# A change to a kernel

A Trainium2 kernel in raw Bass. Each change is traced through the code before it is run; then its result is given, and at the end why.

## The inputs

From the reference program:

~~~python
D_MODEL = 2048
BATCH = 1
SEQ = 256
DEPTH = 1
N_MEM = 256
EPS = 1e-6
CONV_WIDTH = D_MODEL
CONV_K = 31
GLA_HEADS = 4
GLA_DK = D_MODEL // 2
GLA_DV = D_MODEL
GLA_DKH = GLA_DK // GLA_HEADS
GLA_DVH = GLA_DV // GLA_HEADS
GLA_RANK = 16
GLA_TAU = 16.0
CHUNK = 64
MEM_HEADS = 4
MEM_HD = 128
MEM_WIDTH = MEM_HEADS * MEM_HD
N_BRANCH = 3
SPLIT_SIZES = [
    CONV_WIDTH,
    CONV_WIDTH,
    CONV_WIDTH,
    GLA_DK,
    GLA_DK,
    GLA_DV,
    GLA_DV,
    GLA_RANK,
    MEM_WIDTH,
    MEM_WIDTH,
    N_BRANCH * D_MODEL,
]
SPLITS = [int(s) for s in np.cumsum(SPLIT_SIZES)[:-1]]
D_IN = int(sum(SPLIT_SIZES))
_first_inputs = first_inputs
_narrow_inputs = first_inputs
N_HEADS = 16
HEAD_DIM = 128
N_KV_HEADS = 4
KV_REP = N_HEADS // N_KV_HEADS
D_ATTN = N_HEADS * HEAD_DIM
D_KV = N_KV_HEADS * HEAD_DIM
IDX_HEADS = 8
IDX_DIM = 64
TOPK_MAX = 256
Q_BLOCK = 128
SGU_CHUNK = 128
SGU_GROUPS = 16
D_SGU = D_MODEL
SGU_GROUP_DIM = D_SGU // SGU_GROUPS
D_FF = 4 * D_MODEL
def setup_inputs(seed=0):
    out = dict(first_inputs(seed))
    for name, value in second_inputs(seed + 1).items():
        if name != "x":
            out[name + "_2"] = value
    for name, value in third_inputs(seed + 2).items():
        if name != "x":
            out[name + "_3"] = value
    return out
def setup_inputs(seed=0):
    import zlib
    import numpy as np
    out = dict(_drawn_inputs(seed))
    spreads = {}
    factors = {}
    for name, (base, spread) in spreads.items():
        noise = np.random.default_rng([zlib.crc32(name.encode()), seed]).standard_normal(out[name].shape)
        drawn = base * np.exp(spread * noise) if base else spread * noise
        out[name] = __import__('jax').numpy.asarray(drawn.astype(out[name].dtype))
    for name, factor in factors.items():
        out[name] = (out[name] * factor).astype(out[name].dtype)
    return out
~~~

## The kernel

This version passes the check below. Parts that the changes do not touch are left out, as marked.

~~~python
from contextlib import ExitStack
import numpy as np
import concourse.bass as bass
from concourse import mybir
F32 = mybir.dt.float32
F32R = mybir.dt.float32r
ACT = mybir.ActivationFunctionType
ALU = mybir.AluOpType
AX = mybir.AxisListType
P = 128
T = 256
TT = T // P
D = 2048
DC = D // P
EPS = 1e-6
GLA_HEADS, GLA_LEVELS = 4, 7
# ... lines 17 to 22 left out
    def add(name, units, kc=DC, cols=256):
# ... lines 24 to 33 left out
        for part, c in FF_ORDER:
# ... lines 35 to 50 left out
    _n += _c
NVEC = _n
class Stage:
# ... lines 54 to 59 stand in the diff
    split_by = {}
    gains = []
def by_quarter(end, groups):
    return [end - groups + -(-(q + 1) * groups // 4) for q in range(4)]
def build(nc, ins, out, blocks):
    plan = stream_plan(blocks)
    units = [(name, u, kc, cols) for name, n, kc, cols in plan for u in range(n)]
    with ExitStack() as ctx:
        def sb(name, shape):
            return ctx.enter_context(nc.sbuf_tensor(name, shape, F32))
        def sem(name):
            return ctx.enter_context(nc.semaphore(name))
        def twin(name, shape):
            at = -(-nc.sbuf_base // 32) * 32
            return sb(name, shape), nc.alloc_sbuf_tensor_at(name + "_r", shape, F32R, offset=at)
# ... lines 75 to 81 stand in the diff
        vecs = sb("vecs", [P, NVEC])
        ones = sb("ones", [P, P])
        ident = sb("ident", [P, P])
        stat = sb("stat", [P, 4, T])
        small = sb("small", [P, 64])
        psg = ctx.enter_context(nc.psum_tensor("ps_gemm", [P, 4, 512], F32))
        psa = ctx.enter_context(nc.psum_tensor("ps_aux", [P, 4, 512], F32))
# ... lines 89 to 95 stand in the diff
        hi_used = sem("w_hi_used")
        quarters_done = sem("quarters_done")
        split_in = sem("split_in")
        split_hi = sem("split_hi")
        split_done = sem("split_done")
# ... lines 101 to 106 stand in the diff
        gains_in = sem("gains_in")
        st = Stage()
        st.gains, st.split_by = [], {}
        flow = []
        tables_at = -(-nc.sbuf_base // 32) * 32
        class Tables:
            def __init__(s):
                s.at = tables_at
            def sb(s, name, shape):
                at, s.at = s.at, s.at + -(-4 * int(np.prod(shape[1:])) // 32) * 32
                return nc.alloc_sbuf_tensor_at(name, shape, F32, offset=at)
        class stage:
            def __init__(s):
                s.programs = {}
# ... lines 121 to 163 left out
        def prefetch(sp, g0, n):
            g, end = g0 + 2, min(g0 + n + 2, len(units))
            while g < end:
# ... lines 167 to 170 left out
                if pairs >= 2:
                    u0 = units[g][1]
                    with sp.Fori(0, pairs, 1) as i:
                        for j in range(2):
                            for h in range(2):
                                sp.wait_ge(quarters_done, 8 * i + (4 * (g + j) + 2 * h - 6))
# ... lines 177 to 179 left out
                for _ in range(run):
                    for h in range(2):
                        sp.wait_ge(quarters_done, 4 * g + 2 * h - 6)
# ... lines 183 to 187 left out
        def round_weights(act, i2, g, q):
            slot, part, size, n = quarter_of(g, q)
            act.wait_ge(w_ready[slot], 8 * i2 + 16 * (g // 2 + 1))
            if n >= 2:
                act.wait_ge(hi_used, 4 * i2 + (n - 1))
                act.wait_ge(lo_ready, 4 * i2 + (n - 1))
            nc.scalar.activation(w_hi[q % 2][:, 0:size], ring[slot][:, part], ACT.Copy).then_inc(hi_ready, 1)
        def rest_of_weights(dve, i2, g, q):
# ... lines 196 to 228 stand in the diff
                    pe.wait_ge(bank_free, i2 + (g0 + j + 1))
                for q in quarters:
                    ring_slot, part, _, n = quarter_of(g0 + j, q)
                    whi, wlo = w_hi[q % 2], ring_lo[ring_slot][:, part]
                    def sweep(passes, first, last):
                        for c in range(TT if natural else cols // cw):
                            bank = psg[:, 2 * slot + c, :]
                            for k in range(kc // 4):
                                kk = q * (kc // 4) + k
                                for m, (w, r) in enumerate(passes):
                                    start = first and q == 0 and k == 0 and m == 0
                                    stop = last and q == 3 and k == kc // 4 - 1
                                    if natural:
                                        mm = nc.tensor.matmul(bank[:, 0:cols], r[:, kk, c * P:(c + 1) * P],
                                                              w[:, k * cols:(k + 1) * cols], start=start, stop=stop)
                                    else:
# ... lines 245 to 263 stand in the diff
                st.unit += s.n
                s.rhs, s.kind, s.dst, s.src, s.bias, s.scale, s.natural, s.at = rhs, kind, dst, src, bias, scale, natural, at
                s.after, s.rows, s.step = after, rows, step
                s.before = before
# ... lines 268 to 273 stand in the diff
                s.split0 = st.splits
                s.fresh = by_quarter(*st.split_by[after if type(after) is str else "last"]) if after else None
                if feeds and len(feeds[2]) == 2:
                    st.gains.append(feeds[2])
                if split or feeds:
                    st.splits += s.n
                    st.split_by[name] = st.split_by["last"] = (st.splits, s.n)
                s.sums, s.sq0, s.added0 = sums, norm_base[0], st.added
                if sums is not None:
                    st.added += s.n + 1
                    norm_base[0] += s.n
                    norm_base[1] += 1
                if kind not in ACT_ONLY + DVE_ONLY:
                    st.gated += s.n
                if kind in ("silu_mul", "gate_add", "mul_add", "relu2"):
                    st.mids += s.n
# ... lines 290 to 303 stand in the diff
                    assert looped % 2 == 0
                    with pe.Fori(peeled // 2, s.n // 2, 1) as i:
# ... lines 306 to 315 left out
            def feed_gain(s, c):
                return small[:, bass.ds(c, 1)] if len(s.feeds[2]) == 2 else vec(s.feeds[2][0], c)
            def chunks(s, buf, i2, j):
# ... lines 319 to 325 stand in the diff
                if s.natural:
                    d = s.dst[:, :, bass.ds(i2 * 256 + (j * 256 + s.at), 256)]
                elif s.kind not in ("copy_small", "copy_twice"):
                    d = s.chunks(s.dst, i2, j)
                else:
# ... lines 331 to 349 stand in the diff
            def dve_unit(s, dve, u):
# ... lines 351 to 359 stand in the diff
                    nc.scalar.activation(s.chunks(s.split[0], i2, j), s.chunks(s.dst, i2, j), ACT.Copy).then_inc(split_hi, 1)
                if s.feeds:
                    act.wait_ge(bank_free, i2 + (s.g0 + j + 3))
                    for c in range(2):
                        x, hi = (b[:, bass.ds(2 * i2 + (2 * j + c), 1), :].rearrange("p a t -> p (a t)") for b in (s.dst, s.feeds[0]))
                        a = nc.scalar.activation(hi, x, ACT.Identity, scale=s.feed_gain(2 * i2 + (2 * j + c)))
                    a.then_inc(split_hi, 1)
                if s.sums is not None:
                    act.wait_ge(bank_free, i2 + (s.g0 + j + 3))
                    nc.scalar.activation(s.chunks(s.sums, i2, j), s.chunks(s.dst, i2, j), ACT.Square).then_inc(sq_ready, 1)
            def dve_split(s, dve, i2, j):
                if s.split:
                    dve.wait_ge(split_hi, i2 + (s.split0 + j + 1))
                    hi, lo = (s.chunks(x, i2, j) for x in s.split)
                    nc.vector.tensor_tensor(lo, s.chunks(s.dst, i2, j), hi.bitcast(F32), ALU.subtract).then_inc(split_done, 1)
                if s.feeds:
                    dve.wait_ge(split_hi, i2 + (s.split0 + j + 1))
                    for c in range(2):
                        x, hi, lo = (b[:, bass.ds(2 * i2 + (2 * j + c), 1), :].rearrange("p a t -> p (a t)") for b in (s.dst, *s.feeds[0:2]))
                        a = nc.vector.scalar_tensor_tensor(out=lo, in0=x, scalar=s.feed_gain(2 * i2 + (2 * j + c)), in1=hi.bitcast(F32), op0=ALU.mult, op1=ALU.subtract)
                    a.then_inc(split_done, 1)
                if s.sums is not None:
                    total = stat[:, 0:2, :]
                    dve.wait_ge(sq_ready, i2 + (s.sq0 + j + 1))
                    dve.wait_ge(squares_added, i2 + (s.added0 + j + 1))
                    if s.gain:
                        for c in range(2):
                            k = 2 * i2 + (2 * j + c)
                            nc.vector.scalar_tensor_tensor(out=stat[:, 2 + c, :], in0=s.sums[:, bass.ds(k, 1), :].rearrange("p a t -> p (a t)"),
# ... lines 389 to 398 stand in the diff
                    nc.scalar.activation(d, ps, ACT.Copy, scale=s.scale).then_inc(bank_free, 1)
                    return
                if s.kind == "copy_small":
                    nc.scalar.activation(s.dst, psg[0:s.dst.shape[0], 2 * slot, 0:T], ACT.Copy).then_inc(bank_free, 1)
                    return
                if s.kind == "copy_twice":
# ... lines 405 to 407 left out
                    a.then_inc(bank_free, 1)
                    return
                if s.kind in ("sig", "bias"):
                    for c in range(2):
                        o = s.dst[:, bass.ds(2 * i2 + (2 * j + c + s.at), 1), :].rearrange("p a t -> p (a t)")
                        a = nc.scalar.activation(o, ps[:, c, :], ACT.Sigmoid if s.kind == "sig" else ACT.Identity,
                                                 bias=vec(s.bias[0], 2 * i2 + (2 * j + c + s.bias[1])) if s.bias else 0.0)
                    a.then_inc(bank_free, 1)
# ... lines 416 to 418 left out
                act.wait_ge(bank_free, i2 + (s.g0 + j + 1))
                if s.kind in ("gate_set", "gate_add") and s.bias:
                    for c in range(2):
                        a = nc.scalar.activation(tmp[slot][:, c, :], ps[:, c, :], ACT.Sigmoid,
                                                 bias=vec(s.bias[0], 2 * i2 + (2 * j + c + s.bias[1])))
# ... lines 424 to 427 left out
            def dve(s, dve):
                if s.feeds and len(s.feeds[2]) == 2:
                    g, h = (vecs[:, VEC_AT[x]:VEC_AT[x] + DC] for x in s.feeds[2])
                    nc.vector.tensor_tensor(small[:, 0:DC], g, h, ALU.mult).then_inc(gains_in, 1)
                    dve.wait_ge(gains_in, st.gains.index(s.feeds[2]) + 1)
                if s.sums is not None:
                    if s.gain:
                        g = vecs[:, VEC_AT[s.gain]:VEC_AT[s.gain] + DC]
                        nc.vector.tensor_tensor(small[:, 40:40 + DC], g, g, ALU.mult)
                        nc.vector.memset(stat[:, 2:4, :], 0.0)
# ... lines 438 to 459 stand in the diff
                                                           in1=o, op0=ALU.add, op1=ALU.mult)
# ... lines 461 to 467 stand in the diff
                    return
                if s.written:
# ... lines 470 to 472 left out
                if s.kind == "sig_mul":
                    last = nc.vector.tensor_tensor(d, t, d, ALU.mult)
                elif s.kind == "silu":
                    last = nc.vector.tensor_tensor(d, ps, t, ALU.mult)
                elif s.kind == "relu2":
                    nc.vector.tensor_tensor(tmp2[slot][:, :, :], t, t, ALU.mult).then_inc(dve_mid, 1)
                    dve.wait_ge(dve_mid, i2 + (s.mid0 + j + 1))
                    last = nc.vector.tensor_tensor(d, tmp2[slot][:, :, :], by_token(2), ALU.mult)
                elif s.kind == "gate_set":
                    last = nc.vector.tensor_tensor(d, t, s.src[:, bass.ds(2 * i2 + 2 * j, 2), :], ALU.mult)
                else:
# ... lines 484 to 489 left out
                    last = nc.vector.tensor_tensor(d, tmp2[slot][:, :, :], d,
# ... lines 491 to 493 left out
            def __init__(s, *args, dve_body=None, loads=(), pre=None, dve_pre=None, loads_after=None, sp_first=None, ahead=None):
                s.sp_first, s.ahead = sp_first, ahead
                s.prods = [Prod(*a[0], **a[1]) for a in args]
                s.dve_body, s.loads, s.pre, s.dve_pre = dve_body, loads, pre, dve_pre
                s.loads_after = loads_after
                if loads:
                    (s.loaded,) = stage_sems("loaded")
# ... lines 501 to 543 left out
        def products(*args, **kw):
            run = Run(*args, **kw)
            with stage() as block:
                @block.sync
                def _(sp):
                    run.sp(sp)
                @block.tensor
                def _(pe):
                    run.pe(pe)
                @block.scalar
                def _(act):
                    run.act(act)
                @block.vector
                def _(dve):
                    run.dve(dve)
            return run
        class Split:
            def __init__(s, groups, make, raw, hi, lo):
                s.groups, s.make, s.raw, s.hi, s.lo = groups, make, raw, hi, lo
                s.made0, s.split0 = st.made, st.splits
                st.made += groups
                st.splits += groups
                st.split_by["last"] = (st.splits, groups)
# ... lines 567 to 577 left out
        def G(*a, **k):
            return (a, k)
# ... lines 580 to 599 left out
        def rms(dve, link, sums, roots, n, ps=None, out=None):
# ... lines 601 to 609 left out
        def make_split(src, dst, n, gain, split, pick=lambda c: stat[:, 3, :]):
# ... lines 611 to 736 left out
        def first_product(lead, then, gain, src, split, sums, factors, opening=None, mid=None, loads=(), dve_body=None):
# ... lines 738 to 750 left out
                (spilled,) = stage_sems("spilled")
# ... lines 752 to 847 left out
            def __init__(s, x, squares, split, gain):
                s.x, s.squares, s.split, s.gain = x, squares, split, gain
                s.x_in = stage_sems(*[f"x_in{q}" for q in range(4)])
                s.vecs_in, s.consts = stage_sems("vecs_in", "consts_in")
                st.splits += 4
                st.split_by["last"] = (st.splits, 4)
                norm_base[0] += 4
# ... lines 855 to 891 left out
        def last_norm(src, gain, dst, add=None, add_in=None):
# ... lines 893 to 1070 left out
        S = arena
        H = pair(1, 0)
        state = {"x": ins["x_t"]}
        def enter(gain, then, **kw):
            split = (arena_r[1], arena_r[0])
            (name, _, _), lead = then[0][0], dict(then[0][1])
            if st.unit == 0:
                opening = Opening(S[0], S[7], (arena_r[4], arena_r[8]), gain)
                first = G(name, pair(4, 8), "scaled", after=True, **lead)
                return first_product(first, then[1:], gain, S[0], split, None, lambda c: vcol(gain, c), opening=opening, **kw)
            src, gain1, feeds, sums = state["left"]
            spill = nc.dram_tensor(f"residual_{gain}", (P, DC, T), F32, kind="Internal").ap()
            state["x"] = spill
            first = G(name, pair(*feeds), "scaled", after=True, **lead)
            return first_product(first, then[1:], gain, src, split, sums, lambda c: small[:, c:c + 1], mid=(spill, S[8], gain1), **kw)
        def block_1(own):
# ... lines 1087 to 1090 left out
            U, CV = S[3], S[5]
# ... lines 1092 to 1106 left out
            def first_taps(dve, prods):
                (conv_b,) = prods
                dve.wait_ge(bank_free, conv_b.g0 + 2)
                for u in range(2):
                    conv_b.dve_unit(dve, u)
                dve.wait_ge(bank_free, conv_b.g0 + 2 + 2)
# ... lines 1113 to 1118 left out
            def other_taps(dve, prods):
                g0, rounds = prods[0].g0, DC // 4 - 1
                dve.wait_ge(bank_free, g0 + 2)
                n = 4 * sum(p.n for p in prods) // rounds
                with dve.Fori(0, rounds, 1) as r:
# ... lines 1124 to 1130 stand in the diff
                              G("gla_v", H, "copy", dst=Vn, natural=True), G("gate0", H, "sig", dst=Y, bias=("b_gate", 0)), dve_body=other_taps,
                              loads=(("level_masks", masks[:, :, :]), ("w_alpha2", wal2)))
            quarter = lambda buf: (lambda q: buf[:, 4 * q:4 * q + 4, :])
            gated = Split(4, lambda dve, q: nc.vector.tensor_tensor(quarter(CV)(q), quarter(CV)(q), quarter(U)(q), ALU.mult),
# ... lines 1135 to 1150 stand in the diff
                return mm
# ... lines 1152 to 1162 stand in the diff
            B, LA = S[4], S[3]
            def z_pe(pe):
                pe.wait_ge(tables.loaded, 32)
                pe.wait_ge(bank_free, alpha.g0 + 3)
                for c in range(8):
                    mm = nc.tensor.matmul(psa[:, c // 2, (c % 2) * T:(c % 2 + 1) * T], wal2[:, c * P:(c + 1) * P],
                                          alpha_t, start=True, stop=True)
                mm.then_inc(z_done, 1)
            def z_act(act, n):
# ... lines 1172 to 1174 left out
                if n == 13:
                    act.wait_ge(z_log, 1)
                    nc.scalar.activation(LA[:, 8:16, :], LA[:, 0:8, :], ACT.Ln, bias=1.0).then_inc(z_log, 1)
# ... lines 1178 to 1198 left out
                    v.tensor_tensor_scan(B[:, c, :], LA[:, c, :], LA[:, c, :], 0.0, ALU.add, ALU.bypass).then_inc(decays_in, 1)
            return z_pe, z_act, z_dve
        def gla_output(O, CV, M, o_used, top_done):
# ... lines 1202 to 1208 stand in the diff
            n = 4
            mean = psa[:, 0:2, :].rearrange("p b (k t) -> p (b k) t", k=2)
            with stage() as block:
# ... lines 1212 to 1331 left out
        def gated_linear_attention(QK, Vn, masks, stt, tables, decays_in):
# ... lines 1333 to 1342 left out
            with stage() as block:
# ... lines 1344 to 1454 left out
                def _(pe):
# ... lines 1456 to 1459 left out
                    for h in range(GLA_HEADS):
# ... lines 1461 to 1485 left out
                        for c in range(4):
                            if c > 1:
                                pe.wait_ge(o_used, 4 * h + c - 1)
                            col, bank = (4 * h + c) * P, psa[:, 1 + 2 * (c % 2), :]
                            nc.tensor.matmul(bank[:, 0:T], Vn[:, 0, col:col + P], stt[:, 0, :], start=True, stop=False)
                            nc.tensor.matmul(bank[:, P:T], Vn[:, 1, col:col + P], stt[:, 1, P:T], start=False, stop=True).then_inc(o_done, 1)
# ... lines 1492 to 1500 left out
        def rwkv(own):
            sb = own.sb
            RK, VD, LW, AA = S[2], S[3], S[4], S[5]
            spill_g = nc.dram_tensor("gate_rwkv_spill", (P, DC, T), F32, kind="Internal").ap()
            blk = sb("head_ones", [P, P])
            masks64 = sb("chunk_masks", [P, 2, 2, CH])
# ... lines 1507 to 1513 stand in the diff
            TS, KK, W2 = S[8], VD[:, 8:16, :], S[7][0:96, :, :].rearrange("p c t -> p (c t)")
            side = Prod("gate_rwkv", H, "sig", dst=S[6])
            steps, tanh_in, tanh_out, low_done, low_used, kk_in, kk_squared, kk_sums, kk_root = stage_sems(
# ... lines 1517 to 1519 left out
            with stage() as block:
                @block.sync
                def _(sp):
                    side.sp(sp)
                    for q in range(4):
                        sp.wait_ge(bank_free, side.g0 + 2 * q + 4)
# ... lines 1526 to 2201 left out
        def mla(own):
            QA, QN, RO = S[2], S[5], S[6]
# ... lines 2204 to 2209 left out
            def rotated(dve, prods):
# ... lines 2211 to 2230 left out
                dve.wait_ge(bank_free, q_nope.g0 + 2)
# ... lines 2232 to 2240 left out
            def qk(h, ps):
                half = slice(64 * (h % 2), 64 * (h % 2) + 64)
                for t in range(TT):
                    tk = slice(t * P, (t + 1) * P)
                    terms = [(QN[:, h, tk], QN[:, 8 + h, :]), (RO[half, h // 2, tk], QA[half, 8, :])]
                    for n, (left, right) in enumerate(terms if t == 0 else terms[::-1]):
                        mm = nc.tensor.matmul(ps[:, t * T:(t + 1) * T], left, right, start=n == 0, stop=n == 1)
                return mm
# ... lines 2249 to 2258 stand in the diff
        def block_2(own):
            tri = own.sb("causal_t", [P, P])
            w_out = sparse_attention(own, tri)
            X = S[6]
            steps = []
# ... lines 2264 to 2273 stand in the diff
        def feed_forward(w_out, steps):
            _, b_sums, _, _, _, _ = norm_base
# ... lines 2276 to 2323 left out
        def sparse_attention(own, tri):
            sb = own.sb
            Q, KI, V4 = S[2], S[3], S[3]
            wi = sb("index_weights", [P, TT, IH])
            onehot = flat(S[7][0:RB], 8, 10)
            rel = sb("rel_bias_sb", [RB, NH])
            exch = sb("exchange", [P, P])
# ... lines 2331 to 2338 stand in the diff
            RBs = [S[5], S[6]]
            RBv = [r[:, 0:12, :].rearrange("p c t -> p (c t)").rearrange("p (h z) -> p h z", h=8) for r in RBs]
            scratch = nc.dram_tensor("bias_scratch", (NH, 512), F32, kind="Internal").ap()
            pe_b, act_b, dma_b = stage_sems("bias_done", "bias_copied", "bias_moved")
            idx_done, relu_done, steps, scaled = stage_sems("index_done", "relu_done", "dve_steps", "scaled")
            keys_in, weights_turned = stage_sems("index_keys_in", "index_weights_turned")
            RL = S[7][:, 0:2, :]
            SC = S[7][:, 2:4, :]
            WK = S[7][:, 4:6, :]
# ... lines 2348 to 2457 left out
            U, VS = S[4], S[7]
# ... lines 2459 to 2468 left out
            def chunks(n):
                x, p = gelus[n]
                return x[:, 2 * p:2 * p + 2, :]
# ... lines 2472 to 2528 left out
            def loads(sp, qk_done):
# ... lines 2530 to 2535 left out
                act_first=act_first, dve_between=dve_between, loads=loads, table=(dma_b, 48))
            gate_a.written = oc_done
# ... lines 2538 to 2544 stand in the diff
                def _(sp):
                    sp.wait_ge(qk_done, NH)
                    sp.wait_ge(spilled, 64)
                    sp.dma_start(X[:, :, :], residual).then_inc(x_in, 16)
# ... lines 2549 to 2551 left out
                def _(pe):
                    def mixes(a):
                        if a == 0:
                            pe.wait_ge(mix_in, 3)
                        for g in range(a, min(a + 2, 16)):
                            ps = psa[:, g % 4, :]
# ... lines 2558 to 2561 left out
                            nc.tensor.matmul(ps[:, T:T + P], ones[:, :], ws[:, g, :], start=True, stop=True).then_inc(mix, 1)
# ... lines 2563 to 2623 left out
        for n, part in ((1, block_1), (2, block_2), (3, block_3)):
# ... lines 2625 to 2629 left out
def to_units(w, cols=256):
# ... lines 2631 to 2642 left out
    at = 0
# ... lines 2644 to 2656 left out
    cols = []
# ... lines 2658 to 2668 left out
    for name, lo, hi in (("sa_q", 0, 2048), ("sa_k", 2048, 2560), ("sa_v", 2560, 3072), ("sa_qi", 3072, 3584),
                         ("sgu_u", 3656, 5704), ("sgu_v", 5704, 7752), ("gate_a", 7752, 9800), ("gate_b", 9800, 11848)):
# ... lines 2671 to 2681 left out
    for name, lo, hi in (("rwkv_rk", 1088, 3136), ("rwkv_v", 3136, 4160), ("z_mla", 4544, 5568), ("z_rwkv", 5568, 6592),
                         ("gate_mla", 6592, 8640), ("gate_rwkv", 8640, 10688), ("mla_qkv_a", 0, 1024)):
# ... lines 2684 to 2720 left out
    for d, (after, before) in enumerate(((row < col, row > col), (row > col, row < col))):
# ... lines 2722 to 2733 left out
def kernel(**inputs):
# ... lines 2735 to 2738 left out
    ins = {k: nc.dram_tensor("in_" + k, v.shape, F32, kind="ExternalInput").ap() for k, v in arrays.items()}
# ... lines 2740 to 2744 left out
~~~

## The check

Each version is built for the chip and then run in the instruction-level simulator with its race detector on. The run must end, and the outputs must be finite and agree with the reference within bounds. A version can fail by a data race, a semaphore race, a deadlock, NaN or inf, wrong values, a read of memory that it has not written, or a refusal by the build. The simulator fills memory that was never written with NaN and refuses most reads of bytes that still belong to an earlier tile.

## Change 1, to the kernel above

~~~diff
--- before.py
+++ after.py
@@ -54,6 +54,8 @@
     unit = 0
     gated = 0
     mids = 0
+    halves = 0
+    totals = 0
     made = 0
     added = 0
     splits = 0
@@ -75,7 +77,9 @@
         HALF = DC * 256 // 2
         ring, ring_lo = zip(*[twin(f"ring{i}", [P, HALF]) for i in range(4)])
         w_hi = [ctx.enter_context(nc.sbuf_tensor(f"w_hi{i}", [P, HALF // 2], F32R)) for i in range(2)]
+        arenas_at = -(-nc.sbuf_base // 32) * 32
         arena, arena_r = zip(*[twin(f"arena{i}", [P, DC, T]) for i in range(9)])
+        arenas_r = nc.alloc_sbuf_tensor_at("arenas_r", [P, 9, DC, T], F32R, offset=arenas_at)
         Y, Tm = arena[2:4]
         tmp = [sb(f"act_tmp{i}", [P, 2, T]) for i in range(2)]
         tmp2 = [sb(f"dve_tmp{i}", [P, 2, T]) for i in range(2)]
@@ -89,7 +93,7 @@
         def vec(name, c):
             return vecs[:, bass.ds(c + VEC_AT[name], 1)]
         def pair(hi, lo, a=0, b=DC):
-            return arena_r[hi][:, a:b, :], arena_r[lo][:, a:b, :]
+            return arena_r[hi][:, a:b, :], arena_r[lo][:, a:b, :], arenas_r[:, min(hi, lo):max(hi, lo) + 1:abs(hi - lo), a:b, :], int(hi < lo)
         w_ready = [sem(f"w_ready{i}") for i in range(4)]
         hi_ready = sem("w_hi_ready")
         lo_ready = sem("w_lo_ready")
@@ -101,6 +105,8 @@
         bank_free = sem("bank_free")
         act_ready = sem("act_ready")
         dve_mid = sem("dve_mid")
+        half_copied = sem("half_copied")
+        totalled = sem("totalled")
         const_in = sem("const_in")
         out_done = sem("out_done")
         squares_added = sem("squares_added")
@@ -196,33 +202,36 @@
             slot, part, size, n = quarter_of(g, q)
             dve.wait_ge(hi_ready, 4 * i2 + (n + 1))
             nc.vector.tensor_tensor(ring_lo[slot][:, part], ring[slot][:, part], w_hi[q % 2][:, 0:size].bitcast(F32), ALU.subtract).then_inc(lo_ready, 1)
-        def unit_work(eng, quarter, g0, i2, j, epilogue, split):
+        def unit_work(eng, quarter, g0, i2, j, epilogue, split, late):
             more = g0 + j + 1 + (i2 if type(i2) is int else 0) < len(units)
             at, g = (0, g0 + j + i2) if type(i2) is int else (i2, g0 + j)
             quarter(eng, at, g, 2)
             quarter(eng, at, g, 3)
             if more:
                 quarter(eng, at, g + 1, 0)
-            epilogue(i2, j)
+            if not late:
+                epilogue(i2, j)
             if more:
                 quarter(eng, at, g + 1, 1)
+            if late:
+                epilogue(i2, j)
             split(i2, j)
-        def all_units(eng, quarter, g0, n, epilogue, split):
+        def all_units(eng, quarter, g0, n, epilogue, split, late=False):
             other = g0 + n >= len(units) or units[g0 + n][2:] != units[g0][2:]
             looped = n - 2 if other else n
             if looped >= 4:
                 assert n % 2 == 0
                 with eng.Fori(0, looped // 2, 1) as i:
                     for j in range(2):
-                        unit_work(eng, quarter, g0, 2 * i, j, epilogue, split)
+                        unit_work(eng, quarter, g0, 2 * i, j, epilogue, split, late)
             else:
                 looped = 0
             for u in range(looped, n):
-                unit_work(eng, quarter, g0, u - u % 2, u % 2, epilogue, split)
-        def pe_body(pe, g0, rhs, natural, fresh=None):
+                unit_work(eng, quarter, g0, u - u % 2, u % 2, epilogue, split, late)
+        def pe_body(pe, g0, rhs, natural, fresh=None, wide=False):
             name, _, kc, cols = units[g0]
             cw = 96 if cols == 192 else min(cols, P)
-            r_hi, r_lo = rhs
+            r_hi, r_lo, r_both, rest_half = rhs
             def body(i2, j, quarters=range(4)):
                 slot = (g0 + j) % 2
                 if 0 in quarters:
@@ -245,19 +254,30 @@
                                         mm = nc.tensor.matmul(bank[0:cw, 0:T], w[:, k * cols + c * cw:k * cols + (c + 1) * cw],
                                                               r[:, kk, :], start=start, stop=stop)
                         return mm
+                    def wide_sweep(first):
+                        for c in range(2):
+                            bank = psg[:, 2 * slot + c, :]
+                            halves = bank.rearrange("p (h t) -> p h t", h=2)
+                            for k in range(kc // 4):
+                                kk, w = q * (kc // 4) + k, (whi if first else wlo)[:, k * cols + c * P:k * cols + (c + 1) * P]
+                                if first:
+                                    mm = nc.tensor.matmul(halves, w, r_both[:, :, kk, :], start=q == 0 and k == 0, stop=False)
+                                else:
+                                    mm = nc.tensor.matmul(halves[:, rest_half, :], w, r_hi[:, kk, :], start=False, stop=q == 3 and k == kc // 4 - 1)
+                        return mm
                     if fresh is not None:
                         pe.wait_ge(split_done, fresh[q])
                     pe.wait_ge(hi_ready, 4 * i2 + (n + 1))
-                    sweep([(whi, r_hi), (whi, r_lo)], True, False).then_inc(hi_used, 1)
+                    (wide_sweep(True) if wide else sweep([(whi, r_hi), (whi, r_lo)], True, False)).then_inc(hi_used, 1)
                     pe.wait_ge(lo_ready, 4 * i2 + (n + 1))
-                    sweep([(wlo, r_hi)], False, True).then_inc(quarters_done, 1)
+                    (wide_sweep(False) if wide else sweep([(wlo, r_hi)], False, True)).then_inc(quarters_done, 1)
             return body
         ACT_ONLY = ("copy", "bias", "copy_small", "copy_twice", "copy_groups", "sig")
         DVE_ONLY = ("resid", "bias_mul", "mul_add", "scaled")
         def by_token(n):
             return stat[:, 3:4, :].broadcast_to([P, n, T])
         class Prod:
-            def __init__(s, name, rhs, kind, dst=None, src=None, bias=None, scale=1.0, natural=False, at=0, after=False, rows=P, step=2, split=None, needs_loads=False, sums=None, also=None, before=None, gain=None, feeds=None):
+            def __init__(s, name, rhs, kind, dst=None, src=None, bias=None, scale=1.0, natural=False, at=0, after=False, rows=P, step=2, split=None, needs_loads=False, sums=None, also=None, before=None, gain=None, feeds=None, wide=False):
                 s.g0 = st.unit
                 assert units[s.g0][:2] == (name, 0), (units[s.g0], name)
                 s.n = [x[1] for x in plan if x[0] == name][0]
@@ -268,6 +288,12 @@
                 s.also = also
                 s.feeds = feeds
                 s.written = None
+                assert not (wide and (natural or rows != P))
+                s.wide, s.total0, s.half0 = wide, st.totals, st.halves
+                if wide:
+                    st.halves += s.n
+                if wide and kind != "copy":
+                    st.totals += s.n
                 s.gain = gain
                 s.split, s.needs_loads = split, needs_loads
                 s.act0, s.mid0 = st.gated, st.mids
@@ -290,14 +316,14 @@
             def sp(s, sp):
                 prefetch(sp, s.g0, s.n)
             def pe(s, pe):
-                body = pe_body(pe, s.g0, s.rhs, s.natural)
+                body = pe_body(pe, s.g0, s.rhs, s.natural, wide=s.wide)
                 peeled = 2 if s.fresh is not None else 0
                 looped = s.n - peeled if s.n >= 4 + peeled else 0
                 if looped == 0:
                     peeled = s.n
                 for u in range(peeled):
                     if u == 0 and s.fresh is not None:
-                        pe_body(pe, s.g0, s.rhs, s.natural, s.fresh)(0, 0)
+                        pe_body(pe, s.g0, s.rhs, s.natural, s.fresh, s.wide)(0, 0)
                     else:
                         body(u - u % 2, u % 2)
                 if looped:
@@ -319,7 +345,7 @@
                 return buf[0:s.rows, bass.ds(s.step * i2 + (s.step * j + s.at), 2), :]
             def views(s, i2, j):
                 slot = (s.g0 + j) % 2
-                ps = psg[0:s.rows, 2 * slot:2 * slot + 2, 0:T]
+                ps = tmp2[slot][:, :, :] if s.wide else psg[0:s.rows, 2 * slot:2 * slot + 2, 0:T]
                 if s.kind == "copy_groups":
                     by_group = "p t (g n) -> p t g n"
                     return slot, ps.rearrange(by_group, g=2), s.dst[:, 2 * (i2 + j):2 * (i2 + j) + 2, :].rearrange("p g (t n) -> p t g n", t=TT)
@@ -331,19 +357,40 @@
                     d = None
                 return slot, ps, d
             def act(s, act):
-                all_units(act, round_weights, s.g0, s.n, lambda i2, j: s.act_epilogue(act, i2, j), lambda i2, j: s.act_split(act, i2, j))
+                all_units(act, round_weights, s.g0, s.n, lambda i2, j: s.act_epilogue(act, i2, j), lambda i2, j: s.act_split(act, i2, j), s.wide)
             def act_part(s, act, u, part):
                 s.part(round_weights, s.act_epilogue, act, u, part)
             def dve_part(s, dve, u, part):
                 s.part(rest_of_weights, s.dve_epilogue, dve, u, part)
             def part(s, quarter, epilogue, eng, u, part):
                 g = s.g0 + u
-                if part == 3:
+                if part == 3 and not s.wide:
                     epilogue(eng, u - u % 2, u % 2)
                 if part < 2:
                     quarter(eng, 0, g, part + 2)
                 elif g + 1 < len(units):
                     quarter(eng, 0, g + 1, part - 2)
+                if part == 3 and s.wide:
+                    epilogue(eng, u - u % 2, u % 2)
+            def halves(s, j):
+                slot = (s.g0 + j) % 2
+                both = psg[:, 2 * slot:2 * slot + 2, :].rearrange("p c (h t) -> p c h t", h=2)
+                return slot, both[:, :, 0, :], both[:, :, 1, :]
+            def half_out(s, act, i2, j):
+                slot, _, second = s.halves(j)
+                act.wait_ge(quarters_done, 4 * i2 + (4 * (s.g0 + j) + 4))
+                act.wait_ge(bank_free, i2 + (s.g0 + j + 1))
+                nc.scalar.activation(tmp[slot][:, :, :], second, ACT.Copy, scale=s.scale if s.kind == "copy" else 1.0).then_inc(half_copied, 1)
+            def total(s, dve, i2, j):
+                slot, first, _ = s.halves(j)
+                dve.wait_ge(bank_free, i2 + (s.g0 + j + 2))
+                dve.wait_ge(half_copied, i2 + (s.half0 + j + 1))
+                if s.kind == "copy" and s.scale != 1.0:
+                    nc.vector.scalar_tensor_tensor(out=s.chunks(s.dst, i2, j), in0=first, scalar=s.scale, in1=tmp[slot][:, :, :], op0=ALU.mult, op1=ALU.add).then_inc(bank_free, 1)
+                elif s.kind == "copy":
+                    nc.vector.tensor_tensor(s.chunks(s.dst, i2, j), first, tmp[slot][:, :, :], ALU.add).then_inc(bank_free, 1)
+                else:
+                    nc.vector.tensor_tensor(tmp2[slot][:, :, :], first, tmp[slot][:, :, :], ALU.add).then_inc(totalled, 1)
             def act_unit(s, act, u):
                 for part in range(4):
                     s.act_part(act, u, part)
@@ -351,9 +398,9 @@
                 for part in range(4):
                     s.dve_part(dve, u, part)
             def pe_unit(s, pe, u):
-                pe_body(pe, s.g0, s.rhs, s.natural, s.fresh if u == 0 else None)(u - u % 2, u % 2)
+                pe_body(pe, s.g0, s.rhs, s.natural, s.fresh if u == 0 else None, s.wide)(u - u % 2, u % 2)
             def pe_quarter(s, pe, u, q):
-                pe_body(pe, s.g0, s.rhs, s.natural, s.fresh if u == 0 else None)(u - u % 2, u % 2, (q,))
+                pe_body(pe, s.g0, s.rhs, s.natural, s.fresh if u == 0 else None, s.wide)(u - u % 2, u % 2, (q,))
             def act_split(s, act, i2, j):
                 if s.split:
                     act.wait_ge(bank_free, i2 + (s.g0 + j + 3))
@@ -389,10 +436,16 @@
                                                            scalar=small[:, bass.ds(k + 40, 1)], in1=stat[:, 2 + c, :], op0=ALU.mult, op1=ALU.add)
                     nc.vector.tensor_tensor(total, total, s.chunks(s.sums, i2, j), ALU.add).then_inc(squares_added, 1)
             def act_epilogue(s, act, i2, j):
-                if s.kind in DVE_ONLY:
+                if s.kind in DVE_ONLY and not s.wide:
                     return
                 slot, ps, d = s.views(i2, j)
-                act.wait_ge(quarters_done, 4 * i2 + (4 * (s.g0 + j) + 4))
+                if s.wide:
+                    s.half_out(act, i2, j)
+                    if s.kind == "copy" or s.kind in DVE_ONLY:
+                        return
+                    act.wait_ge(totalled, i2 + (s.total0 + j + 1))
+                else:
+                    act.wait_ge(quarters_done, 4 * i2 + (4 * (s.g0 + j) + 4))
                 if s.kind in ACT_ONLY:
                     act.wait_ge(bank_free, i2 + (s.g0 + j + 2))
                 if s.kind in ("copy", "copy_groups"):
@@ -438,22 +491,31 @@
                     nc.vector.memset(stat[:, 0:2, :], 0.0).then_inc(squares_added, 1)
                 if s.kind not in ACT_ONLY:
                     dve.wait_ge(bank_free, s.g0 + 2)
-                all_units(dve, rest_of_weights, s.g0, s.n, lambda i2, j: s.dve_epilogue(dve, i2, j), lambda i2, j: s.dve_split(dve, i2, j))
+                all_units(dve, rest_of_weights, s.g0, s.n, lambda i2, j: s.dve_epilogue(dve, i2, j), lambda i2, j: s.dve_split(dve, i2, j), s.wide)
             def dve_epilogue(s, dve, i2, j):
-                if s.kind in ACT_ONLY:
-                    return
+                if s.wide:
+                    s.total(dve, i2, j)
+                if s.kind not in ACT_ONLY:
+                    s.dve_finish(dve, i2, j)
+            def dve_finish(s, dve, i2, j):
                 slot, ps, d = s.views(i2, j)
-                dve.wait_ge(bank_free, i2 + (s.g0 + j + 2))
+                if s.wide:
+                    dve.wait_ge(totalled, i2 + (s.total0 + j + 1))
+                else:
+                    dve.wait_ge(bank_free, i2 + (s.g0 + j + 2))
                 if s.kind == "scaled":
-                    dve.wait_ge(quarters_done, 4 * i2 + (4 * (s.g0 + j) + 4))
+                    if not s.wide:
+                        dve.wait_ge(quarters_done, 4 * i2 + (4 * (s.g0 + j) + 4))
                     nc.vector.scalar_tensor_tensor(out=d, in0=ps, scalar=s.scale, in1=by_token(2), op0=ALU.mult, op1=ALU.mult).then_inc(bank_free, 1)
                     return
                 if s.kind == "resid":
-                    dve.wait_ge(quarters_done, 4 * i2 + (4 * (s.g0 + j) + 4))
+                    if not s.wide:
+                        dve.wait_ge(quarters_done, 4 * i2 + (4 * (s.g0 + j) + 4))
                     nc.vector.tensor_tensor(d, ps, d, ALU.add).then_inc(bank_free, 1)
                     return
                 if s.kind == "bias_mul":
-                    dve.wait_ge(quarters_done, 4 * i2 + (4 * (s.g0 + j) + 4))
+                    if not s.wide:
+                        dve.wait_ge(quarters_done, 4 * i2 + (4 * (s.g0 + j) + 4))
                     for c in range(2):
                         o = s.dst[:, bass.ds(2 * i2 + (2 * j + c), 1), :].rearrange("p a t -> p (a t)")
                         a = nc.vector.scalar_tensor_tensor(out=o, in0=ps[:, c, :], scalar=vec(s.bias, 2 * i2 + (2 * j + c)) if s.bias else 0.0,
@@ -461,7 +523,8 @@
                     a.then_inc(bank_free, 1)
                     return
                 if s.kind == "mul_add":
-                    dve.wait_ge(quarters_done, 4 * i2 + (4 * (s.g0 + j) + 4))
+                    if not s.wide:
+                        dve.wait_ge(quarters_done, 4 * i2 + (4 * (s.g0 + j) + 4))
                     nc.vector.tensor_tensor(tmp2[slot][:, :, :], ps, s.src[:, bass.ds(2 * i2 + 2 * j, 2), :], ALU.mult).then_inc(dve_mid, 1)
                     dve.wait_ge(dve_mid, i2 + (s.mid0 + j + 1))
                     nc.vector.tensor_tensor(d, tmp2[slot][:, :, :], d, ALU.add).then_inc(bank_free, 1)
@@ -1124,7 +1187,7 @@
                     for i in range(n):
                         rest_of_weights(dve, (n // 4) * r, g0 + (i + 2) // 4, (i + 2) % 4)
                         taps(dve, r + 1, i * 4 * K31 // n, (i + 1) * 4 * K31 // n)
-            enter("ln_in_g", (G("conv_a", H, "copy", dst=U), G("conv_b", H, "sig_mul", dst=U)), dve_body=first_taps)
+            enter("ln_in_g", (G("conv_a", H, "copy", dst=U, wide=True), G("conv_b", H, "sig_mul", dst=U)), dve_body=first_taps)
             QK, V = S[6], S[7]
             Vn = V[:, :, :].rearrange("p c t -> p (c t)").rearrange("p (t n) -> p t n", t=TT)
             tables = products(G("gla_q", H, "copy", dst=QK, scale=1.0 / 16, step=4), G("gla_k", H, "copy", dst=QK, at=2, step=4),
@@ -1135,16 +1198,16 @@
                           quarter(CV), quarter(arena_r[8]), quarter(arena_r[5]))
             summed = stage_sems("z_done", "z_abs", "z_log", "decays_in")
             layer_norm_silu(CV, "conv_ln_g", "conv_ln_b", S[8], G("conv_z", H, "silu", dst=U), U, gated, lambda q: (conv_step, 4 * K31 * (q + 1)),
-                            (G("alpha", H, "copy_small", dst=alpha_t), G("conv_out", pair(8, 5), "bias_mul", after=True, dst=Y, bias="b_conv_out")),
+                            (G("alpha", H, "copy_small", dst=alpha_t), G("conv_out", pair(8, 5), "bias_mul", after=True, dst=Y, bias="b_conv_out", wide=True)),
                             lambda alpha: log_decays(alpha, alpha_t, wal2, tables, *summed))
             o_used, top_done = gated_linear_attention(QK, Vn, masks, stt, tables, summed[3])
             O = QK
             M, MH, MQ, MV = S[4], pair(7, 4), S[6], S[5]
             gla_output(O, CV, M, o_used, top_done)
             MVn = MV[:, 0:4, :].rearrange("p c t -> p (c t)").rearrange("p (t n) -> p t n", t=TT)
-            products(G("gate2a", H, "sig", dst=Tm, bias=("b_gate", 32)),
-                     G("mem_k", MH, "copy", after=True, dst=MQ), G("mem_v", MH, "copy", dst=MVn, natural=True),
-                     G("mem_q", H, "copy", dst=MQ, at=4, scale=float(128 ** -0.5)))
+            products(G("gate2a", H, "sig", dst=Tm, bias=("b_gate", 32), wide=True),
+                     G("mem_k", MH, "copy", after=True, dst=MQ, wide=True), G("mem_v", MH, "copy", dst=MVn, natural=True),
+                     G("mem_q", H, "copy", dst=MQ, at=4, scale=float(128 ** -0.5), wide=True))
             def mem_qk(h, ps):
                 for t in range(TT):
                     mm = nc.tensor.matmul(ps[:, t * T:(t + 1) * T], MQ[:, 4 + h, t * P:(t + 1) * P], MQ[:, h, :], start=True, stop=True)
@@ -1152,11 +1215,11 @@
             PB = S[8][:, 0:4, :].rearrange("p (b t) s -> p b t s", b=2)
             PT = S[8][:, 4:8, :].rearrange("p (b t) s -> p b t s", b=2)
             _, _, o_done, oc_done = attention(MEM_HEADS, mem_qk, lambda h, s: MVn[:, s, h * P:(h + 1) * P], lambda h: MQ[:, 8 + h, :], PB, PT,
-                                        side=(G("gate2b", H, "sig", dst=Tm, at=8, bias=("b_gate", 40)),))
+                                        side=(G("gate2b", H, "sig", dst=Tm, at=8, bias=("b_gate", 40), wide=True),))
             X = S[5]
             ending = products(G("mem_z", H, "silu_mul", dst=MQ, at=8, split=(arena_r[8], arena_r[6])),
                      G("mem_out", pair(8, 6, 8, 12), "mul_add", after=True, dst=Y, src=Tm, split=(arena_r[4], arena_r[2])),
-                     G("w_out", pair(4, 2), "resid", after=True, dst=X, needs_loads=True, sums=S[7], gain="final_g", feeds=(arena_r[6], arena_r[3], ("final_g", "norm1_g_2"))), loads=((state["x"], X[:, :, :]),),
+                     G("w_out", pair(4, 2), "resid", after=True, dst=X, needs_loads=True, sums=S[7], gain="final_g", feeds=(arena_r[6], arena_r[3], ("final_g", "norm1_g_2")), wide=True), loads=((state["x"], X[:, :, :]),),
                      loads_after=(o_done, MEM_HEADS), dve_pre=lambda dve: dve.wait_ge(oc_done, MEM_HEADS))
             state["left"] = (X, "final_g", (6, 3), ending.prods[-1])
         def log_decays(alpha, alpha_t, wal2, tables, z_done, z_abs, z_log, decays_in):
@@ -1202,7 +1265,7 @@
             b_sq, b_sums, b_in, b_root, _, _ = norm_base
             gla_z = Prod("gla_z", H, "silu_mul", dst=CV, split=(arena_r[8], arena_r[5]), also=Tm)
             state["gla_z"] = gla_z
-            gla_out = Prod("gla_out", pair(8, 5), "mul_add", after=True, dst=Y, src=Tm)
+            gla_out = Prod("gla_out", pair(8, 5), "mul_add", after=True, dst=Y, src=Tm, wide=True)
             mem = make_split(M, M, DC, "mem_ln_g", (arena_r[7], arena_r[4]))
             mem_in, folds = stage_sems("mem_in", "squares_folded")
             squares, mem_squares = S[8], S[6]
@@ -1507,7 +1570,7 @@
             m16_ts = sb("mask16_ts", [P, 2, CH])
             m16_st = sb("mask16_st", [P, 2, CH])
             reset = sb("chunk_reset", [P, T])
-            tables, spilled = enter("g_pre_3", (G("rwkv_rk", H, "copy", dst=RK), G("rwkv_v", H, "copy", dst=VD),
+            tables, spilled = enter("g_pre_3", (G("rwkv_rk", H, "copy", dst=RK, wide=True), G("rwkv_v", H, "copy", dst=VD, wide=True),
                      G("rwkv_da", H, "copy", dst=AA, at=12, rows=96)),
                      loads=(("head_ones", blk[:, :]), ("rwkv_w2", S[7][0:96, :, :]), ("chunk_masks", masks64[:, :, :, :]),
                             ("mask16_ts", m16_ts[:, :, :]), ("mask16_st", m16_st[:, :, :]), ("chunk_reset", reset[:, :])))
@@ -2249,10 +2312,10 @@
             PB = S[4][:, 0:4, :].rearrange("p (b t) s -> p b t s", b=2)
             PT = S[4][:, 4:8, :].rearrange("p (b t) s -> p b t s", b=2)
             (gate_mla,), _, o_done, _ = attention(8, qk, lambda h, s: VN[:, s, h * P:(h + 1) * P], lambda h: OA[:, h, :], PB, PT,
-                      side=(G("gate_mla", H, "sig", dst=S[7]),), quarters=28, split=(arena_r[2], arena_r[3]),
+                      side=(G("gate_mla", H, "sig", dst=S[7], wide=True),), quarters=28, split=(arena_r[2], arena_r[3]),
                       gate=([S[k][:, 8:12, :] for k in (4, 3)], [S[k][:, 12:16, :] for k in (4, 3)], lambda h: S[4 - h % 2][:, 8 + h // 2, :]))
             ending = products(G("br_mla", pair(2, 3), "mul_add", after=True, dst=S[8], src=S[7], split=(arena_r[5], arena_r[8])),
-                              G("w_out_3", pair(5, 8), "copy", after=True, dst=Tm, sums=S[4]), loads=((state["x"], S[6][:, :, :]),),
+                              G("w_out_3", pair(5, 8), "copy", after=True, dst=Tm, sums=S[4], wide=True), loads=((state["x"], S[6][:, :, :]),),
                               loads_after=(o_done, 8), ahead=(gate_mla, 7))
             return ending.loaded
         IH, NH, NKV, TOPK, RB = 8, 16, 4, 64, 32
@@ -2264,10 +2327,10 @@
             for part, c in FF_ORDER:
                 F, hi = 2 + c % 2, 7 + c % 2
                 if part == 1:
-                    steps.append(G(f"ff1_{c}", pair(1, 5), "relu2", dst=S[F], split=(arena_r[hi], arena_r[F])))
+                    steps.append(G(f"ff1_{c}", pair(1, 5), "relu2", dst=S[F], split=(arena_r[hi], arena_r[F]), wide=True))
                 else:
                     steps.append(G(f"ff2_{c}", pair(hi, F), "resid", after=f"ff1_{c}", dst=X, sums=S[4] if c == 3 else None, gain="final_g_2" if c == 3 else None,
-                                   feeds=(arena_r[7], arena_r[5], ("final_g_2", "g_pre_3")) if c == 3 else None))
+                                   feeds=(arena_r[7], arena_r[5], ("final_g_2", "g_pre_3")) if c == 3 else None, wide=True))
             steps[0] = (steps[0][0], {**steps[0][1], "after": True})
             last = feed_forward(w_out, steps)
             state["left"] = (X, "final_g_2", (7, 5), last)
@@ -2331,8 +2394,8 @@
             bvec = flat(S[7][0:NH], 10, 12)
             causal = sb("causal", [P, 2, TT, T])
             VN = V4[:, 12:16, :].rearrange("p c t -> p (c t)").rearrange("p (t n) -> p t n", t=TT)
-            tables, spilled = enter("norm1_g_2", (G("sa_q", H, "copy", dst=Q, scale=float(128 ** -0.5)), G("sa_k", H, "copy", dst=KI),
-                     G("sa_v", H, "copy", dst=VN, natural=True), G("sa_qi", H, "copy", dst=KI, at=4),
+            tables, spilled = enter("norm1_g_2", (G("sa_q", H, "copy", dst=Q, scale=float(128 ** -0.5), wide=True), G("sa_k", H, "copy", dst=KI, wide=True),
+                     G("sa_v", H, "copy", dst=VN, natural=True), G("sa_qi", H, "copy", dst=KI, at=4, wide=True),
                      G("sa_ki", H, "copy_small", dst=KI[0:72, 9, :])),
                      loads=(("bucket_onehot", onehot), ("rel_bias", rel[:, :]), ("exchange", exch[:, :]),
                             ("causal", causal[:, :, :, :]), ("causal_t", tri[:, :])))
@@ -2538,7 +2601,7 @@
             residual = state["x"]
             X = S[6]
             gate_b = Prod("gate_b", H, "gate_add", dst=Q, src=VS, split=(arena_r[3], arena_r[2]))
-            w_out = Prod("w_out_2", pair(3, 2), "resid", after=True, dst=X, sums=S[4], feeds=(arena_r[1], arena_r[5], ("norm2_g_2",)))
+            w_out = Prod("w_out_2", pair(3, 2), "resid", after=True, dst=X, sums=S[4], feeds=(arena_r[1], arena_r[5], ("norm2_g_2",)), wide=True)
             (x_in,) = stage_sems("x_in")
             with stage() as block:
                 @block.sync
~~~

### Trace

1. Hunks in diff order.
 - `Stage`: counters `halves`, `totals`.
 - `arenas_r`: an F32R alias [P, 9, 16, 256] at `arenas_at`.
 - `pair` returns four items.
 - Semaphores `half_copied`, `totalled`.
 - `unit_work`/`all_units`: `late` moves the epilogue after quarter 1 of the next unit.
 - `pe_body`: `wide_sweep`, 512 moving columns into one `psg` bank.
 - `Prod`: `wide`, `total0`, `half0`; `views` gives `tmp2[slot]` as source.
 - `part`, `halves`, `half_out`, `total`: ACT copies one half to `tmp`, DVE adds the other.
 - `act_epilogue`, `dve_epilogue`, `dve_finish`: waits on `totalled`.
 - Call sites: `wide=True` on conv_a, conv_out, gate2a, mem_k, mem_q, gate2b, w_out, gla_out, rwkv_rk, rwkv_v, gate_mla, w_out_3, ff1/ff2, sa_q, sa_k, sa_qi, w_out_2.

2. Alias geometry. Each arena is 16*256*4 = 16384 bytes per partition, a multiple of 32, so `at` in `twin` adds no gap and arena k stands at `arenas_at + 16384*k`. That is where `arenas_r[:, k]` lies. `alloc_sbuf_tensor_at` adds no new arena bytes. `pair(6,3)` slices 3:7:3, giving 3 and 6; `pair(8,6,8,12)` slices 6:9:2, giving 6 and 8, chunks 8 to 11; `pair(1,0)` gives 0 and 1. All are two planes inside nine.

3. Who writes those bytes? The splits write `arena_r[...]`, and PE now reads `arenas_r`. Bytes and dtype F32R agree, so memory is written before the read. Ordering is `pe.wait_ge(split_done, fresh[q])`, unchanged. Whether some builder rule on float32r producers follows the tensor name is not printed, and the Trainium skill does not say. This stays a residual risk.

4. PE shapes. `r_both[:, :, kk, :]` is [P, 2, 256], 512 columns; `halves` is [P, 2, 256] fp32, 2048 bytes: exactly one bank. The Trainium skill's PSUM page allows up to 512 fp32 output columns in one bank. Partition is dim 0; the plane step is free-axis. Legal.

5. Accumulation. Bank c of a unit: start at q=0, k=0 covers both halves, so every bit is cleared, then set. Later matmuls use `start=False`. The low-weight sweep adds `wlo*r_hi` only into `halves[:, rest_half, :]`. Question: does `int(hi < lo)` choose the wrong half? For `pair(1,0)`, rest_half=0 is the lo plane; for hi<lo it is plane 1, lo again. Both halves are summed afterwards, so whi*hi + whi*lo + wlo*hi results whichever half takes it. The `stop` stands on a matmul that writes only one half; per the same page `last_mm` has no observable effect on hardware. The start flag is not repeated in the second sweep, so nothing is cleared. Closed.

6. Bank release. PE takes unit g after `bank_free >= g+1`, and `g+2` means unit g-1 is free, `g+3` unit g. `half_out` waits `quarters_done >= 4g+4`, then `bank_free >= g+1`, so the user of `tmp[slot]` at g-2 is finished. `total` waits `bank_free >= g+2` and `half_copied >= half0+u+1`. ACT reads the banks first, DVE after ACT's increment: no collision between ACT and DVE. PE is by then in the other slot's banks, and returns only after `bank_free >= g+3`. Closed.

7. `tmp2[slot]` as source. `total(g)` writes it after units up to g-1 are free, which covers every reader of unit g-2. For "sig", ACT waits `totalled >= total0+u+1`, then reads `tmp2` and increments `bank_free`. For relu2, ACT waits `totalled` and reads `tmp2` into `tmp`; `total` had already consumed `tmp`, so that overwrite is ordered. The act_ready wait before DVE rewrites `tmp2` is in lines left out. For mul_add, `tmp2 = tmp2*src` is a same-address in-place operation after a `totalled` wait, then `dve_mid`. The same-engine read-after-write therefore has semaphores.

8. Counts. `half0` advances for every wide unit; `totals` only where kind is not "copy", and `total` increments `totalled` only in the same case. `enter` rebuilds the lead with kind "scaled" while `**lead` retains `wide`, so conv_a, sa_q and rwkv_rk count as totals, and `total` takes the final branch. The assertion `not (wide and (natural or rows != P))` holds for all marked calls; rwkv_da (rows=96), mem_v and sa_v (natural) are unmarked.

9. Scale. mem_q is "copy" with 128**-0.5: ACT copies second*scale, DVE does first*scale + tmp. For sa_q as "scaled", `half_out` uses 1.0 and `dve_finish` applies `s.scale` once. Correct.

10. Does the late epilogue deadlock? With quarter index n, rounding (g+1,1) is n=4g+5 and waits `hi_used >= 4g+4`, i.e. through (g,3). PE can complete that without unit g's epilogue. (g+1,0) on PE needs only unit g-1 free. ACT and DVE both finish quarter (g+1,1) before their epilogue. First trip g0, a middle trip i=1 (units 2, 3) and the peeled last two units follow the same rule; `if more` guards the end. At a wide to narrow border, the next unit starts with quarter 2, whose rounding waits (g+1,0), which needs only g-1. No cycle in `all_units`.

11. `bank_free` increments now come from DVE for wide copies. sa_k (DVE) to sa_v (ACT) to sa_qi (DVE): each waits `g+2` before its increment, so counts stay ordered. w_out_3's `act_split` waits `g+3` before squaring the DVE-written dst. Closed.

12. Overwriting of operands. sa_q reads pair(6,3) and sa_k writes S[3]; `total` follows `half_copied`, which follows `quarters_done` of the sa_k unit, later than all sa_q matmuls in PE order. Safe.

13. Custom drivers. `part` puts quarter 1 before the epilogue when wide, as `late` does. In `attention`, gate2b and gate_mla now need ACT to wait on DVE within a unit; DVE needs `half_copied` from ACT. Question: can DVE, before its part 3, wait on an attention step that ACT issues after its part 3? The attention body is left out. Likewise whether `first_product`, `layer_norm_silu` and `Run` drive wide DVE_ONLY units through `act_part`/`act` so that `half_out` runs, and whether any of those bodies borrows `tmp` or `tmp2`. These cannot be decided from the printed lines. Products whose DVE body visibly bypasses the epilogue, such as gla_q under `other_taps`, which calls `rest_of_weights` directly, were left narrow; conv_b under `first_taps` is narrow too.

14. Weighing. No printed line fails. The riskiest new access is DVE's read of the half bank beside ACT's read, closed by `dve.wait_ge(half_copied, i2 + (s.half0 + j + 1))`. What remains is a possible wait cycle in the unseen attention interleaving, ranked first, and then a builder objection to the alias. The forecast is that the version passes.

Verdict before the run: it passes the check (chance of passing: 69 in 100).

### Result

The version read memory that it had not written, or went out of bounds.

~~~text
RuntimeError: Attempt to read data for sbuf tensor arenas_r_62 (id: 34) accessed memory that's potentially conflicting with
  - arena4_r_57 (line 76, 
~~~

## Trying a fix

Steps 3 and 14 had named a builder objection to the alias, not this refusal by the simulator. The cut message shows a read through `arenas_r_62` refused over bytes tied to `arena4_r_57`, the `twin` tensor whose name the splits write. One F32R tensor must serve writer and reader, so `arena_r` has to become planes of `arenas_r`.

~~~diff
--- before.py
+++ after.py
@@ -79,6 +79,7 @@
         w_hi = [ctx.enter_context(nc.sbuf_tensor(f"w_hi{i}", [P, HALF // 2], F32R)) for i in range(2)]
         arenas_at = -(-nc.sbuf_base // 32) * 32
-        arena, arena_r = zip(*[twin(f"arena{i}", [P, DC, T]) for i in range(9)])
+        arena = [sb(f"arena{i}", [P, DC, T]) for i in range(9)]
         arenas_r = nc.alloc_sbuf_tensor_at("arenas_r", [P, 9, DC, T], F32R, offset=arenas_at)
+        arena_r = [arenas_r[:, i, :, :] for i in range(9)]
         Y, Tm = arena[2:4]
         tmp = [sb(f"act_tmp{i}", [P, 2, T]) for i in range(2)]
~~~

Splits, feeds and both kinds of sweep then name one tensor, with addresses and dtype unchanged, so bytes written as F32R are read under their own name. No byte of space is added. Printed uses only slice `arena_r`; a left-out line could need a tensor handle. If the simulator tests the whole span between planes 4 and 8, F32 data in planes 5 to 7 would still conflict. A wait cycle in the left-out attention body may also have been hidden. Passing is somewhat likelier than not. Chance of passing: 66 in 100.

The patched version passed the check.

The pass confirms that split writes and wide reads under one tensor satisfy the simulator; the patched version was not run on a chip. The patch moves no byte and adds no wait, so it only quiets the check while the program does the same as before. It gives up no overlap and no wide product. The step 3 risk concerned a builder rule, whereas the simulator refused. The forecast's attention wait cycle was a guess at left-out lines.

## Why change 1 failed

The stated check refuses a read of bytes that still belong to an earlier tile, and the runs show that equal addresses and dtype do not make two tensors one for it. Overlap alone is not refused, since the F32 arenas still overlap `arenas_r` in the patched version.

Before the change, `pair` returned slices of the same `arena_r` tensors that the splits wrote, so each read used its writer's tensor.

By the code only the checker objects: `pe.wait_ge(split_done, fresh[q])` orders the first read after the splits. The body of `Opening`, which is handed `(arena_r[4], arena_r[8])` and makes the first of those splits, is left out, so its writes and their increments are taken from its arguments and its split counts.

The trace in hindsight. Step 3 reached the place and let it go. It noted that the splits write `arena_r[...]` while "PE now reads `arenas_r`", then said that "memory is written before the read" because bytes and dtype agree. That is right for the order of events, but it does not answer the simulator's rule on ownership. It left only a possible builder rule open, and step 14 ranked that below an attention wait cycle.

Step 14's "No printed line fails" was therefore false: `wide_sweep` reads through the printed `arenas_r` line's tensor, and that read is refused. Step 2's address arithmetic is right, but it proves the overlap rather than permission to read through it.

The wait cycle feared in steps 13 and 14 is not what stopped this run, and the patched version passed the check.

To carry over. When a change adds an overlapping SBUF tensor with `alloc_sbuf_tensor_at`, check that each read uses the tensor through which the bytes were last written, or a slice or bitcast of it. Equal addresses and correct semaphores do not satisfy this simulator.
